# A change to a kernel

A Trainium2 kernel in raw Bass. Each change is traced through the code before it is run; then its result is given, and at the end why.

## The inputs

From the reference program:

~~~python
D_MODEL = 1024
BATCH = 1
SEQ = 256
DEPTH = 1
N_HEADS_ATTN = 8
HEAD_DIM = 64
D_ATTN = N_HEADS_ATTN * HEAD_DIM
Q_BLOCK = 128
D_SSM = D_MODEL // 2
SSM_GROUP = 16
N_SSM_GROUPS = D_SSM // SSM_GROUP
SSM_STATE = 64
DT_MIN = 1e-3
DT_MAX = 1e-1
N_EXPERT_GROUPS = 4
EXPERTS_PER_GROUP = 8
N_EXPERTS = N_EXPERT_GROUPS * EXPERTS_PER_GROUP
TOP_K = 2
D_EXPERT = D_MODEL // 4
D_IN_PROJ = 3 * D_ATTN + N_HEADS_ATTN + D_SSM + 2 * D_MODEL
EPS = 1e-6
NEG_INF = -1e30
DEPTH_2 = 2
N_MIXERS = 2
MEM_LEN = 256
MEM_HEADS = 4
MEM_WIDTH = MEM_HEADS * HEAD_DIM
MIX_WIDTH = D_MODEL - MEM_WIDTH
CONV_WIDTH = 31
MOBA_HEADS = MIX_WIDTH // HEAD_DIM
MOBA_BLOCK = 256
MOBA_TOPK = 3
Q_CHUNK = 64
N_GROUPS = 4
EXPERT_TOPK = 2
D_EXPERT_2 = 512
LN_EPS = 1e-5
DEEPNORM_ALPHA = (2 * DEPTH_2) ** 0.25
DEEPNORM_BETA = (8 * DEPTH_2) ** -0.25
N_CONV_LAYERS = (DEPTH_2 + 1) // 2
N_MOBA_LAYERS = DEPTH_2 // 2
_drawn_inputs = setup_inputs
def setup_inputs(seed=0):
    out = dict(first_inputs(seed))
    for name, value in second_inputs(seed + 1).items():
        if name != "x":
            out[name + "_2"] = value
    return out
def setup_inputs(seed=0):
    import zlib
    import numpy as np
    out = dict(_drawn_inputs(seed))
    spreads = {}
    factors = {'norm_mix_g': 3.116,
     'q_norm_g': 8.0,
     'k_norm_g': 5.363,
     'ssm_A_re': 64.0,
     'ssm_B_re': 3.074,
     'ssm_C_re': 2.871,
     'b_router_group': 12.714,
     'b_router_expert': 14.719,
     'conv_dw_b_2': 5.36,
     'conv_ln_g_2': 74.06,
     'conv_ln_b_2': 71.112,
     'b_rg_2': 7.703,
     'b_re_2': 21.683,
     'norm_ffn_g': 3.304}
    for name, (base, spread) in spreads.items():
        noise = np.random.default_rng([zlib.crc32(name.encode()), seed]).standard_normal(out[name].shape)
        drawn = base * np.exp(spread * noise) if base else spread * noise
        out[name] = __import__('jax').numpy.asarray(drawn.astype(out[name].dtype))
    for name, factor in factors.items():
        out[name] = (out[name] * factor).astype(out[name].dtype)
    return out
~~~

## The kernel

This version passes the check below. Parts that the changes do not touch are left out, as marked.

~~~python
from contextlib import ExitStack
import numpy as np
import concourse.bass as bass
from concourse import mybir
ALU = mybir.AluOpType
ACT = mybir.ActivationFunctionType
AX = mybir.AxisListType
F32 = mybir.dt.float32
I32 = mybir.dt.int32
P = 128
D = 1024
KD = D // P
T = 256
TH = T // P
HD = 64
NE, NG, EPG = 32, 4, 8
NR = NG + NE
TOP_K = 2
CAP = 64
PAIRS = NE // 2
# ... lines 21 to 23 left out
NQ = 4
# ... lines 25 to 27 left out
MIX = 768
MT = MIX // P
PAD = TAPS - 1
SLOT = 4096
NSLOT = 6
NBUF = 4
ALPHA = (2 * 2) ** 0.25
# ... lines 35 to 46 left out
NVEC = _n
# ... lines 48 to 55 left out
def _build(ctx, nc, ins, out):
# ... lines 57 to 59 left out
    def flag(name):
        if name not in sems:
            sems[name] = ctx.enter_context(nc.semaphore(name))
        return sems[name]
    ring = sb("ring", [P, NSLOT, SLOT])
    x_sb = sb("x_sb", [P, TH, D])
    xT = sb("xT", [P, KD, T])
    ident = sb("ident", [P, P])
    ones = sb("ones", [P, P])
    before = sb("before", [P, P])
# ... lines 70 to 72 left out
    vec = sb("vec", [P, NVEC])
    rows = sb("rows", [P, 2, D])
# ... lines 75 to 94 left out
    qk_tok = at(2048, TH, 1024)
# ... lines 96 to 99 left out
    y_ssm = at(6144, NQ, T)
# ... lines 101 to 122 left out
    xh = at(0, TH, D)
    S = at(2048, 2, TH, 2 * CAP)
    Sw = at(2560, 2, TH, 2 * CAP)
    SwT = at(3072, T)
    xg = at(3328, 2, KD, 2 * CAP)
    sg = at(5376, 512)
    hT = at(5888, 4, 2 * CAP)
    og = at(6400, D)
    rt = at(7424, 4096)
    rank = at(11520, TH, NE + 2)
    wcomb = at(11588, TH, NE + 2)
    sel = at(11656, TH, NE)
    hh = at(11720, 512)
# ... lines 136 to 140 left out
    gain = rows[:, 0, :]
    mem_tok = at(9216, TH, D)
    memT = at(13312, KD, T)
# ... lines 144 to 150 left out
    rms_r = small[:, 2:4]
    ln_r = small[:, 4:6]
# ... lines 153 to 158 left out
    bn6 = small[:, 128:152].rearrange("p (a b c) -> p a b c", a=2, b=2)
    bn2 = small[:, 152:156].rearrange("p (a b) -> p a b", a=2)
# ... lines 161 to 174 left out
    psum = ctx.enter_context(nc.psum_tensor("psum", [P, 8, 512], F32))
    bank_full = [flag(f"bank_full{b}") for b in range(8)]
    bank_free = [flag(f"bank_free{b}") for b in range(8)]
    plan, uses = {}, [0] * 8
    def use(name, bank):
        plan[name] = (bank, uses[bank])
        uses[bank] += 1
    turn = [0]
    def use2(*name):
        use(name, turn[0] % 2)
        turn[0] += 1
    def plan_attention(name, heads):
        for n in range(2 * heads):
            use((name, "score", n), 2 + n % 2)
# ... lines 189 to 197 stand in the diff
    for q in range(NQ):
        for b in range(2, 6):
            use(("bu", q, b), b)
        use(("y", q), 6 + q % 2)
    for w in "qk":
        for th in range(TH):
            use2(w, th)
    use2("f")
    for th in range(TH):
# ... lines 207 to 209 left out
        for th in range(TH):
# ... lines 211 to 220 left out
    plan_turn("memT")
    for n in range(4):
        use2("res1", n)
    use2("memk")
    for th in range(TH):
# ... lines 226 to 236 stand in the diff
    use2("mean")
    use2("var")
    plan_attention("at2", 4)
    for n in range(4):
# ... lines 241 to 247 stand in the diff
        use2("mk", n)
    for th in range(TH):
        use2("mv0", th)
    for th in range(TH):
        use2("mv1", th)
# ... lines 253 to 259 left out
    def open_bank(pe, *name):
        b, m = plan[name]
        if m:
            pe.wait_ge(bank_free[b], m)
# ... lines 264 to 266 left out
    def full(eng, *name):
        b, m = plan[name]
        eng.wait_ge(bank_full[b], m + 1)
        return psum[:, b, :]
    def read_out(ins, *name):
        ins.then_inc(bank_free[plan[name][0]], 1)
    def evacuated(eng, *name):
        b, m = plan[name]
        eng.wait_ge(bank_free[b], m + 1)
# ... lines 276 to 284 left out
    used = [flag(f"used{s}") for s in range(2 * NSLOT)]
    loads, moe_uses = [0] * (2 * NSLOT), [0] * (2 * NSLOT)
    holder = [None] * NSLOT
    where, moe_loads, moe_used, moe_after = {}, {}, {}, {}
# ... lines 289 to 301 left out
    def load_chunk(sp, c):
# ... lines 303 to 305 left out
        else:
            for half in range(2):
                if prior[half]:
                    sp.wait_ge(used[2 * s + half], prior[half] + SEED)
        sp.dma_start(ring[:, s, :], ins["stream"][CHUNKS.index(c)]).then_inc(loaded[2 * s], 16)
# ... lines 311 to 314 left out
    def moe_slots(e, u):
        if e == "e1":
            return [(6 * u + w, 1, 0) for w in range(6)]
        return [(2 * w, 2, u) for w in range(6)]
# ... lines 319 to 330 stand in the diff
        "pool": ["ident", "masks", "zeros", "powers"]}
    finished = {who: flag(who + "_finished") for who in milestones}
# ... lines 333 to 337 left out
    def after(eng, who, name):
        eng.wait_ge(finished[who], milestones[who].index(name) + 1)
# ... lines 340 to 343 left out
    SEED = 1
    def moe_wait(eng, e, name, value):
        eng.wait_ge(flag("moe_" + name), value + ((int(e[1]) - 1) * per_layer[name] + SEED))
# ... lines 347 to 354 left out
    def _(sp):
        sp.dma_start(x_sb[:, :, :], ins["x"].rearrange("(h p) d -> p h d", p=P)).then_inc(flag("x_loaded"), 16)
        sp.dma_start(vec[:, :], ins["vec"]).then_inc(small_sem, 16)
        sp.dma_start(wf[:, :, :], ins["wf"]).then_inc(small_sem, 16)
        sp.dma_start(brow[:, :], ins["brow"].partition_broadcast(P)).then_inc(small_sem, 16)
        load_chunk(sp, STREAM[0][0])
        for c_ in range(2):
            sp.dma_start(b_blk[:, c_, :, :], ins["b_blk"][c_]).then_inc(flag("b_loaded"), 16)
        sp.dma_start(wr[:, :, :], ins["wr"][0]).then_inc(flag("router_w"), 16)
        for c in STREAM[0][1:]:
            load_chunk(sp, c)
        for part, e in enumerate(("e1", "e2", "e3")):
# ... lines 367 to 369 left out
            def load_pair(u, pair, i):
                for w, (hs, per, at_u) in enumerate(moe_slots(e, u)):
                    sp.wait_ge(used[hs], i * per + (base[hs] + at_u + SEED))
                    load_expert(w, hs, pair)
            def load_expert(w, hs, pair):
                expert = pair * 2 + w % 2
                sp.dma_start(moe_view(e, hs), ins[e + ("_gate", "_up", "_down")[w // 2]][expert, :, :]).then_inc(loaded[hs], 16)
            for w in ((0, 1, 2, 3, 4, 5) if part < 2 else (1, 2, 3, 4, 0, 5)):
                hs = moe_slots(e, 0)[w][0]
# ... lines 379 to 386 left out
            with sp.If(n > 0):
                with sp.Fori(0, n) as k:
                    expert = sp.value_load(ovf[0:1, bass.ds(k + NOVF, 1)], min_val=0, max_val=NE - 1)
                    for w, name in enumerate(("_gate", "_up", "_down")):
                        hs, per, _ = moe_slots(e, 0)[2 * w]
                        sp.wait_ge(used[hs], moe_used[e][hs] + 8 * per + SEED)
                        sp.wait_ge(flag(e + "_ovf_pe"), k * OVF_PE + (0, 2, 2, 4)[w + 1])
                        sp.dma_start(moe_view(e, hs), ins[e + name][expert, :, :]).then_inc(flag(e + f"_ovf_loaded{w}"), 16)
                sp.wait_ge(flag("moe_sum_ready"), int(e[1]))
# ... lines 396 to 404 stand in the diff
        n = [0]
        def step(ins_):
            n[0] += 1
            ins_.then_inc(made, 1)
            po.wait_ge(made, n[0])
        step(po.memset(ident[:, :], 0.0))
        step(po.affine_select(out=ident[:, :], in_=ident[:, :], compare_op=ALU.not_equal, fill=1.0, base=0,
                              pattern=[[-1, P]], channel_multiplier=1))
# ... lines 413 to 415 left out
        step(po.affine_select(out=before[:, :], in_=before[:, :], compare_op=ALU.is_gt, fill=0.0, base=0,
                              pattern=[[1, P]], channel_multiplier=-1))
# ... lines 418 to 427 left out
        step(po.affine_select(out=head_sel, in_=head_sel, compare_op=ALU.is_equal, fill=0.0, base=0,
                              pattern=[[-1, 8], [0, P]], channel_multiplier=1))
# ... lines 430 to 454 left out
    def _(pe):
        mm = pe.matmul
        for name in per_layer:
            pe.sem_inc(flag("moe_" + name), SEED)
        for s in used:
# ... lines 460 to 468 stand in the diff
                close_bank(last, name, n)
        def wait_T(name):
            for n in range(4):
                evacuated(pe, name, n)
        def to_T(w, cols, name, rhs, done=None, first=0, K=KD):
# ... lines 474 to 479 left out
        def to_tok(w, c0, c1, name, th, lhs, k0=0, K=KD, start=True, stop=True, close=True):
# ... lines 481 to 520 left out
        def residual(name, chunks, lhs):
            w = [chunk(pe, c, D) for c in chunks]
            for n in range(4):
                th, hf = n // 2, n % 2
                to_tok(w[0], hf * 512, hf * 512 + 512, (name, n), th, lhs, 0, 4, True, False, False)
                to_tok(w[1], hf * 512, hf * 512 + 512, (name, n), th, lhs, 4, 4, False, True, True)
        def moe(e, tok):
# ... lines 528 to 542 stand in the diff
            mm(psum[:, b, NE:2 * NE], ones[:, :], sel[:, 0, :], start=True, stop=False)
            mm(psum[:, b, NE:2 * NE], before[:, :], sel[:, 1, :], start=False, stop=True)
# ... lines 545 to 565 stand in the diff
                        return i * (2 * per) + (u * per + k)
                    slots = moe_slots(e, u)
                    views = [moe_view(e, s[0]) for s in slots]
                    def arrived(w):
                        hs, per, at_u = slots[w]
                        pe.wait_ge(loaded[hs], i * (16 * per) + 16 * (lbase[hs] + at_u + 1))
                    moe_wait(pe, e, "xgA", c(1))
                    moe_wait(pe, e, "xgB", c(1))
                    for g in range(2):
                        if g == 0:
                            moe_wait(pe, e, "hT", c(0))
                        else:
                            moe_wait(pe, e, "SwT", c(0))
# ... lines 579 to 581 left out
                        for k in range(KD):
                            for x in range(2):
                                last = mm(psum[x * CAP:(x + 1) * CAP, 5 + g, 0:FW], xg[:, u, k, x * CAP:(x + 1) * CAP], wv[x][:, k, :],
                                          start=(k == 0), stop=(k == KD - 1))
                                if k == KD - 1:
                                    last.then_inc(used[slots[2 * g + x][0]], 1)
                    moe_wait(pe, e, "S", c(4, 2))
                    moe_wait(pe, e, "outA", c(0))
                    gather(1 - u, 0)
                    moe_wait(pe, e, "h", c(1))
# ... lines 592 to 594 left out
                    moe_wait(pe, e, "outB", c(0))
# ... lines 596 to 599 left out
                    moe_wait(pe, e, "hT", c(1))
# ... lines 601 to 603 left out
                    for half in range(2):
                        moe_wait(pe, e, ("xgA", "xgB")[half], c(2))
                        for f in range(F):
                            for x in range(2):
                                last = mm(psum[x * CAP:(x + 1) * CAP, (4, 7)[half], :], hT[:, f, x * CAP:(x + 1) * CAP],
                                          wv[x][:, f, half * 512:(half + 1) * 512], start=(f == 0), stop=(f == F - 1))
                                if half and f == F - 1:
                                    last.then_inc(used[slots[4 + x][0]], 1)
                        if half == 0:
                            last.then_inc(flag("moe_down"), 1)
                    moe_wait(pe, e, "SwT", c(1))
                    moe_wait(pe, e, "outA", c(1))
                    for half in range(2):
                        if half:
                            moe_wait(pe, e, "outB", c(1))
                        for th in range(TH):
                            last = mm(psum[:, 2 * th + half, :], SwT[:, th * P:(th + 1) * P], og[:, half * 512:(half + 1) * 512],
                                      start=False, stop=False, skip_group_check=True)
                    last.then_inc(flag("moe_scattered"), 1)
# ... lines 623 to 628 stand in the diff
                    pe.wait_ge(ovv, k_ * OVF_VEC + 2)
                    for half, b in enumerate((4, 7)):
                        for k in range(4):
                            for th in range(TH):
                                mm(psum[:, b, k * CAP:(k + 1) * CAP], tok[:, th, (4 * half + k) * P:(4 * half + k + 1) * P],
# ... lines 634 to 663 left out
            moe_wait(pe, e, "scattered", PAIRS)
# ... lines 665 to 668 left out
        wait_T("hT")
# ... lines 670 to 708 left out
        for th in range(TH):
# ... lines 710 to 752 left out
        pe.wait_ge(flag("gelu"), NQ)
# ... lines 754 to 764 left out
        turn_to_T("memT", mem_tok)
        pe.wait_ge(flag("mixed"), 4)
        residual("res1", ("wo0", "wo1"), mixedT)
        wait_T("memT")
        w = chunk(pe, "memkv", 512)
# ... lines 770 to 779 stand in the diff
                w = chunk(pe, f"c{n // 2}", 512)
            to_T(w, (2 * (n % 2), 2 * (n % 2) + 1), ("conv", n), xT)
        w = chunk(pe, "c3", 512)
        to_T(w, (0, 1), ("qm2",), xT)
        evacuated(pe, "qm2")
# ... lines 785 to 794 left out
        after(pe, "vec", "conv_sq")
        channel_sums("var", sq)
        attention("at2", 4, qz2, lambda h: mem_k[:, h // 2, :], lambda s, h: mem_v[:, s, h * HD:(h + 1) * HD], False)
        for p in range(2):
# ... lines 799 to 808 stand in the diff
        to_T(w, (2, 3), ("mq", 1), xT)
        w = chunk(pe, "m1", 512)
        to_T(w, (0, 1), ("mq", 2), xT)
        to_T(w, (2, 3), ("mk", 0), xT)
# ... lines 813 to 816 left out
        for th in range(TH):
            to_tok(w, 0, 512, ("mv0", th), th, xT)
        w = chunk(pe, "m4", 512)
        for th in range(TH):
# ... lines 821 to 825 left out
        for th in range(TH):
            evacuated(pe, "mv0", th)
            evacuated(pe, "mv1", th)
        evacuated(pe, "qm3")
        attention("at3", 12, qz3, lambda h: kT3[:, h // 2, :], lambda s, h: v3[:, s, h * HD:(h + 1) * HD], True)
        attention("at3m", 4, qz3m, lambda h: mem_k[:, h // 2, :], lambda s, h: mem_v[:, s, h * HD:(h + 1) * HD], False)
        for p in range(6):
            evacuated(pe, "at3", "pv", p)
# ... lines 834 to 840 stand in the diff
        act = ac.activation
        chain = flag("act_chain")
        n_chain = [0]
        def step(ins_):
            n_chain[0] += 1
            ins_.then_inc(chain, 1)
            ac.wait_ge(chain, n_chain[0])
        def copy_out(name, dst, src):
            read_out(act(dst, src, ACT.Copy), *name)
        def attention(name, heads, out_T):
# ... lines 851 to 854 left out
            for n in range(N + LAG + 1):
                if n < N:
                    W = width(n)
                    attn_wait(ac, name, "logits", n + 1)
                    act(P_buf[:, n % NBUF, 0:W], P_buf[:, n % NBUF, 0:W], ACT.Exp, bias=nmax(n), accum_out=psums(n)).then_inc(flag("attn_exp"), 1)
                m = n - LAG
                if 0 <= m < N:
                    W = width(m)
# ... lines 863 to 865 left out
                if m >= 0 and m % 4 == 3:
                    p = m // 4
                    src = full(ac, name, "pv", p)
                    copy_out((name, "pv", p), out_T[:, p, :], src[:, 0:T])
        def moe(e):
            F = 2 if e == "e1" else 4
# ... lines 872 to 877 stand in the diff
            after(ac, "vec", e + "_d21")
            step(act(r_p2, r_d21, ACT.Exp))
            finish(ac, "act", e + "_p2")
            if e != "e3":
# ... lines 882 to 888 stand in the diff
                        return i * (2 * per) + (u * per + k)
                    hs, per, at_u = moe_slots(e, u)[1]
                    ac.wait_ge(used[hs], i * per + (moe_used[e][hs] + at_u + 1 + SEED))
                    act(sg[:, 0:FW], psum[:, 5, 0:FW], ACT.Silu).then_inc(flag("moe_silu"), 1)
                    moe_wait(ac, e, "gathA", c(2))
                    gathered(1 - u)
                    moe_wait(ac, e, "T", c(1))
# ... lines 896 to 901 stand in the diff
                    ac.wait_ge(flag(e + "_ovf_pe"), k_ * OVF_PE + (OVF_PE + 2))
                    act(sg[0:CAP, 0:FW], psum[0:CAP, 5, 0:FW], ACT.Silu).then_inc(flag(e + "_ovf_silu"), 1)
        def rms_norm(squares, got, ready):
            for th in range(TH):
                step(act(squares, x_sb[:, th, :], ACT.Square, accum_out=rms_ms[:, th:th + 1]))
            finish(ac, "act", got + "_sq")
            after(ac, "vec", got + "_ms")
            step(act(rms_r, rms_r, ACT.Sqrt))
# ... lines 910 to 915 stand in the diff
        after(ac, "vec", "ssm_adt")
        step(act(s_mag, s_adt, ACT.Exp))
        finish(ac, "act", "ssm_mag")
        after(ac, "vec", "ssm_angle")
# ... lines 920 to 928 left out
        step(act(f_e, f_abs, ACT.Exp, scale=-1.0))
        step(act(f_l, f_e, ACT.Ln, bias=1.0))
        finish(ac, "act", "f_ln")
        for th in range(TH):
# ... lines 933 to 941 left out
        ac.dma_start(gain, ins["rows"][0:1, :].partition_broadcast(P)).then_inc(flag("gain_loaded"), 16)
# ... lines 943 to 946 left out
        after(ac, "vec", "x1")
        rms_norm(junk, "x1", None)
        src = full(ac, "memk")
        copy_out(("memk",), mem_k[:, :, :], src.rearrange("p (a t) -> p a t", a=2))
        for th in range(TH):
# ... lines 952 to 957 stand in the diff
                after(ac, "vec", f"glu_in{n - 2}")
            step(act(gatez[:, n % 2, :], psum[:, plan[("conv", n)][0], T:2 * T], ACT.Sigmoid))
            finish(ac, "act", f"conv_gate{n}")
        after(ac, "vec", "conv_var")
# ... lines 962 to 967 left out
        def layer_norm(name):
            after(ac, "vec", name + "_var")
            step(act(ln_r, ln_r, ACT.Sqrt))
            finish(ac, "act", name + "_std")
        def load_rows(a):
            for r in range(2):
                ac.dma_start(rows[:, r, :], ins["rows"][a + r:a + r + 1, :].partition_broadcast(P)).then_inc(flag(f"rows{a}"), 16)
        load_rows(1)
        layer_norm("ln21")
        after(ac, "vec", "e2_tok")
# ... lines 978 to 983 stand in the diff
        for th in range(TH):
            src = full(ac, "mv0", th)
            copy_out(("mv0", th), v3[:, th, 0:512], src)
        for th in range(TH):
            src = full(ac, "mv1", th)
# ... lines 989 to 998 left out
    def _(ve):
        chain = flag("vec_chain")
        n_chain = [0]
        tt, ts, stt = ve.tensor_tensor, ve.tensor_scalar, ve.scalar_tensor_tensor
        def step(ins_):
            n_chain[0] += 1
            ins_.then_inc(chain, 1)
            ve.wait_ge(chain, n_chain[0])
        def counted(ins_):
            n_chain[0] += 1
            ins_.then_inc(chain, 1)
            return n_chain[0]
        def tell(name):
            finish(ve, "vec", name)
# ... lines 1013 to 1016 left out
        def rows_over(a, n):
            return a.unsqueeze(1).broadcast_to([P, n, a.shape[1]])
# ... lines 1019 to 1024 stand in the diff
                    read_out(ve.tensor_copy(dst, src), name, n)
                else:
                    read_out(tt(dst, src, over(scale[:, 4 * kk:4 * kk + 4], P, 4, P), ALU.mult), name, n)
        def split_heads(name, dst, src, j0, s1, s2=None):
# ... lines 1029 to 1037 left out
        def attention(name, heads, op, scalar, causal):
# ... lines 1039 to 1042 left out
            for n in range(N + 1):
                if n < N:
# ... lines 1045 to 1048 left out
                    dst = P_buf[:, n % NBUF, 0:W]
# ... lines 1050 to 1054 left out
                    evacuated(ve, name, "score", n)
                    ve.tensor_reduce(nmax(n), dst, AX.X, ALU.max, negate=True).then_inc(flag("attn_logits"), 1)
                if n >= 1:
                    m = n - 1
                    h, th, W = unit(m)
# ... lines 1060 to 1108 stand in the diff
            step(ve.tensor_reduce(r_gmax, r_L[:, :, 0:NG], AX.X, ALU.max))
            step(tt(r_gd, r_L[:, :, 0:NG], over(r_gmax, P, TH, NG), ALU.subtract))
            tell(e + "_gd")
            def first_max(x, top, eq, cand, first, onehot, n):
# ... lines 1113 to 1145 left out
            read_out(ve.tensor_copy(r_cnt, src[:, 2 * NE:3 * NE]), e + "rank")
            def one_hot(par, j):
                s4 = S[:, par, :, :].rearrange("p h (x c) -> p h x c", x=2)
                sw4 = Sw[:, par, :, :].rearrange("p h (x c) -> p h x c", x=2)
                ids = col_id[:, 0:CAP].unsqueeze(1).unsqueeze(1).broadcast_to([P, TH, 2, CAP])
                tt(s4, ids, over(rank[:, :, bass.ds(j * 2, 2)], P, TH, 2, CAP), ALU.is_equal).then_inc(flag("moe_S"), 1)
                moe_wait(ve, e, "S", j * 2 + 1)
                tt(sw4, s4, over(wcomb[:, :, bass.ds(j * 2, 2)], P, TH, 2, CAP), ALU.mult).then_inc(flag("moe_S"), 1)
            def gathered(par):
                ve.tensor_copy(xg[:, par, 4:8, :], psum[:, 7, :].rearrange("p (k c) -> p k c", k=4)).then_inc(flag("moe_xgB"), 1)
# ... lines 1156 to 1161 stand in the diff
                step(ve.tensor_copy(r_expert[:, p, :], col_id[:, 0:NE]))
                step(ts(rank3[:, :, p, :], rank[:, :, 0:NE], -float((p + 1) * CAP), None, ALU.add))
# ... lines 1164 to 1169 left out
            step(tt(item_eq, rows_over(r_pos, NOVF), over(col_id[:, 1:1 + NOVF], P, NOVF, EXTRA * NE), ALU.is_equal))
            step(tt(item_t, item_eq, rows_over(col_id[:, :], NOVF), ALU.mult))
            step(ve.tensor_reduce(r_list[:, 0:NOVF], item_t, AX.X, ALU.add))
            step(tt(item_t, item_eq, rows_over(expert_flat, NOVF), ALU.mult))
# ... lines 1174 to 1195 stand in the diff
                moe_wait(ve, e, "scattered", PAIRS)
                with ve.Fori(0, n) as k_:
                    item = ve.value_load(ovf[0:1, bass.ds(k_, 1)], min_val=0, max_val=EXTRA * NE - 1)
                    ve.wait_ge(ovp, k_ * OVF_PE + OVF_PE)
                    s3, sw3 = S[:, 0, :, 0:CAP], Sw[:, 0, :, 0:CAP]
                    rank_flat, w_flat = (a.rearrange("p h a b -> p h (a b)")[:, :, bass.ds(item, 1)].broadcast_to([P, TH, CAP])
                                         for a in (rank3, wcomb3))
                    tt(s3, rows_over(col_id[:, 0:CAP], TH), rank_flat, ALU.is_equal).then_inc(ovv, 1)
# ... lines 1204 to 1208 left out
                    ve.tensor_copy(SwT[0:CAP, :], psum[0:CAP, 6, 0:T]).then_inc(ovv, 1)
                    ve.wait_ge(flag(e + "_ovf_silu"), k_ + 1)
                    tt(hh[0:CAP, 0:FW], sg[0:CAP, 0:FW], psum[0:CAP, 6, 0:FW], ALU.mult).then_inc(ovv, 1)
                    ve.wait_ge(ovp, k_ * OVF_PE + (OVF_PE + 3))
                    ve.tensor_copy(hT[:, 0:F, 0:CAP], psum[:, 5, 0:FW].rearrange("p (f c) -> p f c", f=F)[:, :, 0:CAP]).then_inc(ovv, 1)
                    ve.wait_ge(ovp, k_ * OVF_PE + (OVF_PE + 4))
                    for half, b in enumerate((4, 7)):
                        ve.tensor_copy(og[0:CAP, half * 512:(half + 1) * 512], psum[0:CAP, b, :]).then_inc(ovv, 1)
# ... lines 1217 to 1225 left out
        step(stt(out=sc(7), in0=sc(6), scalar=-TWO_PI_HI, in1=s_th, op0=ALU.mult, op1=ALU.add))
        step(stt(out=sc(7), in0=sc(6), scalar=-TWO_PI_LO, in1=sc(7), op0=ALU.mult, op1=ALU.add))
        step(ts(sc(5), sc(7), SIN_MAX, -SIN_MAX, ALU.min, ALU.max))
        step(stt(out=sc(6), in0=sc(5), scalar=-1.0, in1=sc(5), op0=ALU.mult, op1=ALU.min))
# ... lines 1230 to 1233 left out
        for k in range(LEVELS):
# ... lines 1235 to 1237 left out
            ve.wait_ge(chain, n)
# ... lines 1239 to 1260 left out
        for c_ in range(2):
# ... lines 1262 to 1273 left out
            ve.wait_ge(chain, n)
        carry = ssm_s[:, 12:16, 0:4]
        def ssm_states(q):
# ... lines 1277 to 1282 left out
            for half in range(2):
# ... lines 1284 to 1290 left out
                ve.wait_ge(chain, n0)
                counted(tt(w_[:, 0, :, :], tmp[:, 0, :, :], zs[:, 0, :, :], ALU.add))
                ve.wait_ge(chain, n1)
                step(tt(w_[:, 1, :, :], tmp[:, 1, :, :], zs[:, 1, :, :], ALU.subtract))
                if half:
                    for b in range(2, 6):
                        ve.sem_inc(bank_free[b], 1)
# ... lines 1298 to 1302 left out
                ve.wait_ge(chain, n)
# ... lines 1304 to 1306 left out
                ve.wait_ge(chain, n0)
                counted(tt(w_[:, 0, :, :], tmp[:, 0, :, :], w_[:, 0, :, :], ALU.subtract))
                ve.wait_ge(chain, n1)
# ... lines 1310 to 1335 left out
        for th in range(TH):
# ... lines 1337 to 1340 left out
        src = full(ve, "f")[:, 0:16].rearrange("p (a h) -> p a h", a=2)
# ... lines 1342 to 1344 left out
        step(stt(out=f_abs, in0=f_raw, scalar=-1.0, in1=f_raw, op0=ALU.mult, op1=ALU.max))
# ... lines 1346 to 1348 left out
        for th in range(TH):
# ... lines 1350 to 1355 left out
        step(stt(out=lf_pos, in0=f_raw, scalar=0.0, in1=f_l, op0=ALU.min, op1=ALU.subtract))
# ... lines 1357 to 1360 left out
        for th in range(TH):
            src = full(ve, "qT", th).rearrange("p (j t) -> p j t", j=4)
            split_heads(("qT", th), qz1[:, :, th * P:(th + 1) * P], src, 0, V("qg"), HD ** -0.5)
        for th in range(TH):
# ... lines 1365 to 1367 left out
        src = full(ve, "F")
# ... lines 1369 to 1380 left out
        for n in range(4):
            src = full(ve, "pa", n).rearrange("p (a t) -> p a t", a=2)
            read_out(tt(mixedT[:, 2 * n:2 * n + 2, :], src, gates[:, 2 * n:2 * n + 2, :], ALU.mult), "pa", n)
            src = full(ve, "ps", n).rearrange("p (a t) -> p a t", a=2)
            read_out(tt(mix_tmp, src, gates[:, 8 + 2 * n:10 + 2 * n, :], ALU.mult), "ps", n)
            evacuated(ve, "pa", n)
            evacuated(ve, "ps", n)
# ... lines 1388 to 1402 stand in the diff
        for n in range(MT):
            after(ve, "act", f"conv_gate{n}")
            src = full(ve, "conv", n)
# ... lines 1406 to 1408 left out
        src = full(ve, "qm2").rearrange("p (a t) -> p a t", a=2)
# ... lines 1410 to 1412 left out
        for n in range(MT):
            ts(conv[:, n, :], hpad[:, n, 0:T], dw[:, n * TAPS:n * TAPS + 1], V("dw_b")[:, n:n + 1], ALU.mult, ALU.add).then_inc(tap, 1)
        with ve.Fori(1, TAPS) as k:
            for n in range(MT):
                ve.wait_ge(tap, k * MT + (n - MT + 1))
                stt(out=conv[:, n, :], in0=hpad[:, n, bass.ds(k, T)], scalar=dw[:, bass.ds(k + n * TAPS, 1)],
                    in1=conv[:, n, :], op0=ALU.mult, op1=ALU.add).then_inc(tap, 1)
        ve.wait_ge(tap, MT * TAPS)
        tell("conv_done")
        src = full(ve, "mean")
# ... lines 1423 to 1427 left out
        src = full(ve, "var")
        read_out(ts(stat[:, 1, :], src[:, 0:T], 1.0 / MIX, 1e-5, ALU.mult, ALU.add), "var")
        evacuated(ve, "var")
        tell("conv_var")
        after(ve, "act", "conv_std")
        step(ve.reciprocal(stat[:, 1, :], stat[:, 1, :]))
# ... lines 1434 to 1446 stand in the diff
        for n in range(3):
            src = full(ve, "mq", n).rearrange("p (a t) -> p a t", a=2)
            split_heads(("mq", n), qz3, src, 2 * n, None)
        src = full(ve, "qm3").rearrange("p (a t) -> p a t", a=2)
# ... lines 1451 to 1463 stand in the diff
    w = w.reshape(k, P, c1 - c0).transpose(1, 0, 2)
    if k * (c1 - c0) < SLOT:
# ... lines 1466 to 1475 left out
def _layout(a):
# ... lines 1477 to 1520 left out
    rows = [a["norm_ffn_g"][0]]
# ... lines 1522 to 1541 left out
~~~

## The check

Each version is built for the chip and then run in the instruction-level simulator with its race detector on. The run must end, and the outputs must be finite and agree with the reference within bounds. A version can fail by a data race, a semaphore race, a deadlock, NaN or inf, wrong values, a read of memory that it has not written, or a refusal by the build. The simulator fills memory that was never written with NaN and refuses most reads of bytes that still belong to an earlier tile. The race detector takes semaphore waits and drains, with what follows from them, as order. Queue order serves between TensorE's matmuls and transposes, except in the row-tile case below; on another engine it does not order a compute instruction's write after an earlier compute instruction's read, whatever the distance. It also counts as data races, when nothing orders them, two engines on one PSUM bank and 32-partition quadrant, reads included; two matmuls from different row tiles of one tiling mode into one bank and quadrant; and two Pool instructions in which different Q7 cores both read or both write the same 16 partitions, the cores being counted from each operand's start partition. A wait on an engine's compute instruction covers its earlier compute instructions. Most reads of SBUF or PSUM bytes last written under another tensor's name are refused, padding included.

## Change 1, to the kernel above

~~~diff
--- before.py
+++ after.py
@@ -189,9 +189,9 @@
             use((name, "pt", n), 4 + n % 2)
         for p in range(heads // 2):
             use((name, "pv", p), 6 + p % 2)
-    def plan_turn(name):
+    def plan_turn(name, first=2):
         for n in range(4):
-            use2(name, n)
+            use((name, n), first + n)
     plan_turn("hT")
     for n in range(2):
         use2("u", n)
@@ -226,11 +226,11 @@
         use2("memv", th)
     def plan_moe(name):
         plan_turn(name + "xT")
-        use2(name + "logits")
-        use2(name + "rank")
+        use((name + "logits",), 6)
+        use((name + "rank",), 7)
     plan_moe("e1")
     before_moe = {"e1": list(uses)}
-    plan_turn("x2T")
+    plan_turn("x2T", 4)
     for n in range(MT):
         use2("conv", n)
     use2("qm2")
@@ -241,7 +241,7 @@
         use2("res2", n)
     plan_moe("e2")
     before_moe["e2"] = list(uses)
-    plan_turn("x3T")
+    plan_turn("x3T", 4)
     for n in range(3):
         use2("mq", n)
     for n in range(3):
@@ -319,12 +319,12 @@
     def moe_view(e, hs):
         return ring[:, hs // 2, (hs % 2) * 2048:(hs % 2) * 2048 + (2 if e == "e1" else 4) * 1024]
     def moe_steps(e):
-        return [e + n for n in ("_zero", "_gd", "_sel", "_d21", "_items")]
+        return [e + n for n in ("_tok0", "_tok", "_zero", "_gd", "_sel", "_d21", "_items")]
     milestones = {
         "vec": ["x_ms", "h_tok", "ssm_adt", "ssm_angle", "ssm_powers2", "ssm_state0", "ssm_state1", "qk_ms", "f_abs",
-                "qk_tok", "logf"] + [f"ssm_state{n}" for n in range(2, 2 * NQ)] + ["y_ssm", "x1", "x1_ms", "e1_tok"] + moe_steps("e1")
-        + ["x2"] + [f"glu_in{n}" for n in range(MT)] + ["conv_done", "conv_sq", "conv_var", "ln21_var", "e2_tok"]
-        + moe_steps("e2") + ["ln22_var", "x3", "ln31_var", "e3_tok"] + moe_steps("e3") + ["ln32_var", "x_final"],
+                "qk_tok", "logf"] + [f"ssm_state{n}" for n in range(2, 2 * NQ)] + ["y_ssm", "x1", "x1_ms"] + moe_steps("e1")
+        + ["x2_0", "x2"] + [f"glu_in{n}" for n in range(MT)] + ["conv_done", "conv_sq", "conv_var", "ln21_var"]
+        + moe_steps("e2") + ["ln22_var", "x3_0", "x3", "ln31_var"] + moe_steps("e3") + ["ln32_var", "x_final0", "x_final"],
         "act": ["x_sq", "x_rms", "ssm_dt", "ssm_mag", "ssm_sin", "qk_rms", "f_ln", "x1_sq", "x1_rms", "e1_ge", "e1_p2"]
         + [f"conv_gate{n}" for n in range(MT)] + ["conv_std", "ln21_std", "e2_ge", "e2_p2", "ln22_std", "ln31_std",
                                                   "e3_ge", "e3_p2", "ln32_std"],
@@ -396,9 +396,10 @@
             if part < 2:
                 for c in STREAM[part + 1]:
                     load_chunk(sp, c)
-        after(sp, "vec", "x_final")
-        sp.dma_start(out.rearrange("(h p) d -> p h d", p=P), x_sb[:, :, :]).then_inc(flag("stored"), 16)
-        sp.wait_ge(flag("stored"), 16)
+        for th, name in enumerate(("x_final0", "x_final")):
+            after(sp, "vec", name)
+            sp.dma_start(out[th * P:(th + 1) * P, :], x_sb[:, th, :]).then_inc(flag("stored"), 16)
+        sp.wait_ge(flag("stored"), 32)
     @block.gpsimd
     def _(po):
         made = flag("pool_made")
@@ -460,9 +461,11 @@
             pe.sem_inc(s, SEED)
         for e in ("e1", "e2", "e3"):
             pe.sem_inc(flag(e + "_ovf_pe"), OVF_PE)
-        def turn_to_T(name, src):
+        def turn_to_T(name, src, ready=None):
             for n in range(4):
                 th, kk = n // 2, n % 2
+                if ready and kk == 0:
+                    after(pe, "vec", ready[th])
                 b = open_bank(pe, name, n)
                 for k in range(4):
                     last = pe.transpose(psum[:, b, k * P:(k + 1) * P], src[:, th, (4 * kk + k) * P:(4 * kk + k + 1) * P], ident[:, :])
@@ -528,15 +531,20 @@
             F = 2 if e == "e1" else 4
             FW = F * P
             lbase = moe_loads[e]
-            turn_to_T(e + "xT", tok)
-            wait_T(e + "xT")
+            turn_to_T(e + "xT", tok, (e + "_tok0", e + "_tok"))
             pe.wait_ge(flag("router_w"), 16 * int(e[1]))
             b = open_bank(pe, e + "logits")
             for th in range(TH):
+                evacuated(pe, e + "xT", 2 * th)
+                evacuated(pe, e + "xT", 2 * th + 1)
                 for k in range(KD):
                     last = mm(psum[:, b, th * NR:(th + 1) * NR], xT[:, k, th * P:(th + 1) * P], wr[:, k, :],
                               start=(k == 0), stop=(k == KD - 1))
             close_bank(last, e + "logits")
+            after(pe, "vec", e + "_zero")
+            for b in range(4):
+                pe.wait_ge(bank_free[b], before_moe[e][b])
+                mm(psum[:, b, :], ones[:, :], og[:, 0:512], start=True, stop=False, skip_group_check=True)
             b = open_bank(pe, e + "rank")
             after(pe, "vec", e + "_sel")
             mm(psum[:, b, 0:NE], before[:, :], sel[:, 0, :], start=True, stop=True)
@@ -545,21 +553,17 @@
             mm(psum[:, b, 2 * NE:3 * NE], ones[:, :], sel[:, 0, :], start=True, stop=False)
             last = mm(psum[:, b, 2 * NE:3 * NE], ones[:, :], sel[:, 1, :], start=False, stop=True)
             close_bank(last, e + "rank")
-            for b in range(8):
+            for b in range(4, 8):
                 pe.wait_ge(bank_free[b], before_moe[e][b])
-            after(pe, "vec", e + "_zero")
-            for b in range(4):
-                mm(psum[:, b, :], ones[:, :], og[:, 0:512], start=True, stop=False, skip_group_check=True)
             def gather(par, half):
                 for k in range(4):
                     for th in range(TH):
                         last = mm(psum[:, (4, 7)[half], k * 2 * CAP:(k + 1) * 2 * CAP], tok[:, th, (4 * half + k) * P:(4 * half + k + 1) * P],
                                   S[:, par, th, :], start=(th == 0), stop=(th == TH - 1))
                 last.then_inc(flag(("moe_gathA", "moe_gathB")[half]), 1)
-            moe_wait(pe, e, "S", 2)
+            moe_wait(pe, e, "S", 1)
             gather(0, 0)
             gather(0, 1)
-            after(pe, "vec", e + "_items")
             with pe.Fori(0, 8) as i:
                 for u in range(2):
                     def c(k, per=1):
@@ -623,6 +627,7 @@
             moe_wait(pe, e, "xgA", PAIRS + 1)
             moe_wait(pe, e, "xgB", PAIRS + 1)
             ovp, ovv = flag(e + "_ovf_pe"), flag(e + "_ovf_vec")
+            after(pe, "vec", e + "_items")
             n = pe.value_load(ovf[0:1, 2 * NOVF:2 * NOVF + 1], min_val=0, max_val=NOVF)
             with pe.If(n > 0):
                 with pe.Fori(0, n) as k_:
@@ -770,10 +775,8 @@
         to_T(w, (0, 1), ("memk",), memT)
         for th in range(TH):
             to_tok(w, 256, 512, ("memv", th), th, memT)
-        after(pe, "vec", "e1_tok")
         moe("e1", xh)
-        after(pe, "vec", "x2")
-        turn_to_T("x2T", x_sb)
+        turn_to_T("x2T", x_sb, ("x2_0", "x2"))
         wait_T("x2T")
         for n in range(MT):
             if n % 2 == 0:
@@ -799,10 +802,8 @@
             evacuated(pe, "at2", "pv", p)
         pe.wait_ge(flag("conv_out"), MT)
         residual("res2", ("w2o0", "w2o1"), yT)
-        after(pe, "vec", "e2_tok")
         moe("e2", x_sb)
-        after(pe, "vec", "x3")
-        turn_to_T("x3T", x_sb)
+        turn_to_T("x3T", x_sb, ("x3_0", "x3"))
         wait_T("x3T")
         w = chunk(pe, "m0", 512)
         to_T(w, (0, 1), ("mq", 0), xT)
@@ -834,7 +835,6 @@
         for p in range(2):
             evacuated(pe, "at3m", "pv", p)
         residual("res3", ("w3o0", "w3o1"), yT)
-        after(pe, "vec", "e3_tok")
         moe("e3", x_sb)
     @block.scalar
     def _(ac):
@@ -872,6 +872,7 @@
             FW = F * P
             def gathered(par):
                 act(xg[:, par, 0:4, :], psum[:, 4, :].rearrange("p (k c) -> p k c", k=4), ACT.Copy).then_inc(flag("moe_xgA"), 1)
+            take_T(e + "xT")
             after(ac, "vec", e + "_gd")
             step(act(r_ge, r_gd, ACT.Exp))
             finish(ac, "act", e + "_ge")
@@ -882,7 +883,6 @@
                 ac.dma_start(wr[:, :, :], ins["wr"][int(e[1])]).then_inc(flag("router_w"), 16)
             moe_wait(ac, e, "gathA", 1)
             gathered(0)
-            after(ac, "vec", e + "_items")
             with ac.Fori(0, 8) as i:
                 for u in range(2):
                     def c(k, per=1):
@@ -896,6 +896,7 @@
                     act(hT[:, 0:F, :], psum[:, 5, 0:FW].rearrange("p (f c) -> p f c", f=F), ACT.Copy).then_inc(flag("moe_hT"), 1)
                     moe_wait(ac, e, "down", c(1))
                     act(og[:, 0:512], psum[:, 4, :], ACT.Copy).then_inc(flag("moe_outA"), 1)
+            after(ac, "vec", e + "_items")
             n = ac.value_load(ovf[0:1, 2 * NOVF:2 * NOVF + 1], min_val=0, max_val=NOVF)
             with ac.If(n > 0):
                 with ac.Fori(0, n) as k_:
@@ -910,6 +911,10 @@
             finish(ac, "act", got + "_rms")
         ac.wait_ge(flag("x_loaded"), 16)
         rms_norm(square_junk, "x", None)
+        def take_T(name):
+            for n in (1, 3):
+                src = full(ac, name, n).rearrange("p (k t) -> p k t", k=4)
+                copy_out((name, n), xT[:, 4:8, (n // 2) * P:(n // 2 + 1) * P], src)
         ac.wait_ge(small_sem, 16 * NSMALL)
         step(act(s_dt, V("log_dt"), ACT.Exp))
         finish(ac, "act", "ssm_dt")
@@ -952,6 +957,7 @@
             src = full(ac, "memv", th)
             copy_out(("memv", th), mem_v[:, th, :], src[:, 0:256])
         moe("e1")
+        take_T("x2T")
         for n in range(MT):
             full(ac, "conv", n)
             if n >= 2:
@@ -978,6 +984,7 @@
         load_rows(3)
         moe("e2")
         layer_norm("ln22")
+        take_T("x3T")
         for n in range(3):
             src = full(ac, "mk", n)
             copy_out(("mk", n), kT3[:, 2 * n:2 * n + 2, :], src.rearrange("p (a t) -> p a t", a=2))
@@ -1019,6 +1026,8 @@
         def take_T(name, scale=None):
             for n in range(4):
                 th, kk = n // 2, n % 2
+                if kk and name not in ("hT", "memT"):
+                    continue
                 src = full(ve, name, n).rearrange("p (k t) -> p k t", k=4)
                 dst = (memT if name == "memT" else xT)[:, 4 * kk:4 * kk + 4, th * P:(th + 1) * P]
                 if scale is None:
@@ -1060,49 +1069,62 @@
                     attn_wait(ve, name, "exp", m + 1)
                     step(ve.reciprocal(precip(m), psums(m)))
                     ts(P_buf[:, m % NBUF, 0:W], P_buf[:, m % NBUF, 0:W], precip(m), None, ALU.mult).then_inc(flag("attn_probs"), 1)
-        def residual(name, alpha):
+        def stats(n):
+            th, hf = n // 2, n % 2
+            step(ve.bn_stats(bn6[:, th, hf, :], x_sb[:, th, hf * 512:(hf + 1) * 512]))
+        def residual(name, alpha, normed):
             for n in range(4):
                 th, hf = n // 2, n % 2
                 src = full(ve, name, n)
                 dst = x_sb[:, th, hf * 512:(hf + 1) * 512]
                 read_out(stt(out=dst, in0=dst, scalar=alpha, in1=src, op0=ALU.mult, op1=ALU.add), name, n)
-            for n in range(4):
                 evacuated(ve, name, n)
-        def moe_sum(e, alpha):
+                if normed:
+                    stats(n)
+        def moe_sum(e, alpha, normed):
             ve.wait_ge(flag("moe_sum_ready"), int(e[1]))
             for n in range(4):
                 th, hf = n // 2, n % 2
                 dst = x_sb[:, th, hf * 512:(hf + 1) * 512]
                 step(stt(out=dst, in0=dst, scalar=alpha, in1=psum[:, n, :], op0=ALU.mult, op1=ALU.add))
-        def layer_norm(name, a):
+                if normed:
+                    stats(n)
+                elif hf:
+                    tell(("x2_0", "x2")[th])
+        def layer_norm(name, a, results):
             for th in range(TH):
-                for hf in range(2):
-                    step(ve.bn_stats(bn6[:, th, hf, :], x_sb[:, th, hf * 512:(hf + 1) * 512]))
-                step(ve.bn_aggr(bn2[:, th, :], bn6[:, th, :, :]))
+                n = counted(ve.bn_aggr(bn2[:, th, :], bn6[:, th, :, :]))
+            ve.wait_ge(chain, n)
             step(ts(ln_r, bn2[:, :, 1], 1e-5, None, ALU.add))
             tell(name + "_var")
             after(ve, "act", name + "_std")
             step(ve.reciprocal(ln_r, ln_r))
+            ve.wait_ge(flag(f"rows{a}"), 32)
             for th in range(TH):
-                step(ts(x_sb[:, th, :], x_sb[:, th, :], bn2[:, th, 0:1], ln_r[:, th:th + 1], ALU.subtract, ALU.mult))
-            ve.wait_ge(flag(f"rows{a}"), 32)
-            step(tt(x_sb[:, :, :], x_sb[:, :, :], rows_over(rows[:, 0, :], TH), ALU.mult))
-            step(tt(x_sb[:, :, :], x_sb[:, :, :], rows_over(rows[:, 1, :], TH), ALU.add))
-        def rms_norm(name, dst):
+                xh_ = x_sb[:, th, :]
+                step(stt(out=xh_, in0=xh_, scalar=bn2[:, th, 0:1], in1=rows[:, 0, :], op0=ALU.subtract, op1=ALU.mult))
+                step(stt(out=xh_, in0=xh_, scalar=ln_r[:, th:th + 1], in1=rows[:, 1, :], op0=ALU.mult, op1=ALU.add))
+                tell(results[th])
+        def rms_norm(name, dst, by=None, results=None):
             after(ve, "act", name + "_sq")
             step(ts(rms_r, rms_ms, 1.0 / D, 1e-6, ALU.mult, ALU.add))
             tell(name + "_ms")
             after(ve, "act", name + "_rms")
             step(ve.reciprocal(rms_r, rms_r))
             for th in range(TH):
-                step(ts(dst[:, th, :], x_sb[:, th, :], rms_r[:, th:th + 1], None, ALU.mult))
+                r_ = rms_r[:, th:th + 1]
+                if by is None:
+                    step(ts(dst[:, th, :], x_sb[:, th, :], r_, None, ALU.mult))
+                else:
+                    step(stt(out=dst[:, th, :], in0=x_sb[:, th, :], scalar=r_, in1=by, op0=ALU.mult, op1=ALU.mult))
+                    tell(results[th])
         def moe(e):
             F = 2 if e == "e1" else 4
             FW = F * P
             n_e = int(e[1]) - 1
-            take_T(e + "xT")
             step(ve.memset(og[:, 0:512], 0.0))
             tell(e + "_zero")
+            take_T(e + "xT")
             src = full(ve, e + "logits")[:, 0:TH * NR].rearrange("p (h n) -> p h n", h=TH)
             read_out(tt(r_L, src, rows_over(brow[:, 8 + n_e * NR:8 + (n_e + 1) * NR], TH), ALU.add), e + "logits")
             evacuated(ve, e + "logits")
@@ -1156,6 +1178,20 @@
             one_hot(0, 0)
             moe_wait(ve, e, "gathB", 1)
             gathered(0)
+            def pair_(u, pair, i):
+                one_hot(1 - u, pair + 1)
+                hs, per, at_u = moe_slots(e, u)[3]
+                ve.wait_ge(used[hs], i * per + (moe_used[e][hs] + at_u + 1 + SEED))
+                moe_wait(ve, e, "silu", pair + 1)
+                tt(hh[:, 0:FW], sg[:, 0:FW], psum[:, 6, 0:FW], ALU.mult).then_inc(flag("moe_h"), 1)
+                moe_wait(ve, e, "gathB", pair + 2)
+                gathered(1 - u)
+                moe_wait(ve, e, "Sw", pair + 1)
+                ve.tensor_copy(SwT[:, :], psum[:, 6, 0:T]).then_inc(flag("moe_SwT"), 1)
+                hs, per, at_u = moe_slots(e, u)[5]
+                ve.wait_ge(used[hs], i * per + (moe_used[e][hs] + at_u + 1 + SEED))
+                ve.tensor_copy(og[:, 512:1024], psum[:, 7, :]).then_inc(flag("moe_outB"), 1)
+            pair_(0, 0, 0)
             evacuated(ve, e + "rank")
             for p in range(EXTRA):
                 step(ts(r_over[:, p, :], r_cnt, float((p + 1) * CAP), None, ALU.is_gt))
@@ -1174,22 +1210,10 @@
             step(ve.tensor_reduce(r_list[:, NOVF:2 * NOVF], item_t, AX.X, ALU.add))
             step(ve.tensor_copy(ovf[:, 0:2 * NOVF + 1], r_list[:, 0:2 * NOVF + 1]))
             tell(e + "_items")
-            with ve.Fori(0, 8) as i:
-                for u in range(2):
-                    def c(k, per=1):
-                        return i * (2 * per) + (u * per + k)
-                    one_hot(1 - u, c(1))
-                    hs, per, at_u = moe_slots(e, u)[3]
-                    ve.wait_ge(used[hs], i * per + (moe_used[e][hs] + at_u + 1 + SEED))
-                    moe_wait(ve, e, "silu", c(1))
-                    tt(hh[:, 0:FW], sg[:, 0:FW], psum[:, 6, 0:FW], ALU.mult).then_inc(flag("moe_h"), 1)
-                    moe_wait(ve, e, "gathB", c(2))
-                    gathered(1 - u)
-                    moe_wait(ve, e, "Sw", c(1))
-                    ve.tensor_copy(SwT[:, :], psum[:, 6, 0:T]).then_inc(flag("moe_SwT"), 1)
-                    hs, per, at_u = moe_slots(e, u)[5]
-                    ve.wait_ge(used[hs], i * per + (moe_used[e][hs] + at_u + 1 + SEED))
-                    ve.tensor_copy(og[:, 512:1024], psum[:, 7, :]).then_inc(flag("moe_outB"), 1)
+            with ve.Fori(0, PAIRS // 2 - 1) as i:
+                pair_(1, i * 2 + 1, i)
+                pair_(0, i * 2 + 2, i + 1)
+            pair_(1, PAIRS - 1, PAIRS // 2 - 1)
             ovp, ovv = flag(e + "_ovf_pe"), flag(e + "_ovf_vec")
             n = ve.value_load(ovf[0:1, 2 * NOVF:2 * NOVF + 1], min_val=0, max_val=NOVF)
             with ve.If(n > 0):
@@ -1388,15 +1412,12 @@
             tt(mixedT[:, 2 * n:2 * n + 2, :], mixedT[:, 2 * n:2 * n + 2, :], mix_tmp, ALU.add).then_inc(flag("mixed"), 1)
             ve.wait_ge(flag("mixed"), n + 1)
         take_T("memT")
-        residual("res1", 1.0)
+        residual("res1", 1.0, False)
         tell("x1")
-        rms_norm("x1", xh)
         ve.wait_ge(flag("gain_loaded"), 16)
-        step(tt(xh, xh, rows_over(gain, TH), ALU.mult))
-        tell("e1_tok")
+        rms_norm("x1", xh, gain, ("e1_tok0", "e1_tok"))
         moe("e1")
-        moe_sum("e1", 1.0)
-        tell("x2")
+        moe_sum("e1", 1.0, False)
         take_T("x2T")
         step(ve.memset(hpad, 0.0))
         step(ve.memset(qz2, 0.0))
@@ -1434,13 +1455,11 @@
         for n in range(MT):
             tt(conv[:, n, :], conv[:, n, :], stat[:, 1, :], ALU.mult).then_inc(flag("conv_norm"), 1)
         attention("at2", 4, ALU.mult, lambda h, th: HD ** -0.5, False)
-        residual("res2", ALPHA)
-        layer_norm("ln21", 1)
-        tell("e2_tok")
+        residual("res2", ALPHA, True)
+        layer_norm("ln21", 1, ("e2_tok0", "e2_tok"))
         moe("e2")
-        moe_sum("e2", ALPHA)
-        layer_norm("ln22", 3)
-        tell("x3")
+        moe_sum("e2", ALPHA, True)
+        layer_norm("ln22", 3, ("x3_0", "x3"))
         take_T("x3T")
         step(ve.memset(qz3, 0.0))
         step(ve.memset(qz3m, 0.0))
@@ -1451,13 +1470,11 @@
         split_heads(("qm3",), qz3m, src, 0, None)
         attention("at3", 12, ALU.mult, lambda h, th: HD ** -0.5, True)
         attention("at3m", 4, ALU.mult, lambda h, th: HD ** -0.5, False)
-        residual("res3", ALPHA)
-        layer_norm("ln31", 5)
-        tell("e3_tok")
+        residual("res3", ALPHA, True)
+        layer_norm("ln31", 5, ("e3_tok0", "e3_tok"))
         moe("e3")
-        moe_sum("e3", ALPHA)
-        layer_norm("ln32", 7)
-        tell("x_final")
+        moe_sum("e3", ALPHA, True)
+        layer_norm("ln32", 7, ("x_final0", "x_final"))
 def _tiles(w, c0, c1, slot=True):
     w = w[:, c0:c1]
     k = w.shape[0] // P
~~~

### Trace

1. Hunks in order.
 - `plan_turn` gives turn n to bank `first + n` (2..5 by default). Logits move to bank 6 and rank to bank 7; x2T and x3T take banks 4..7.
 - Milestones gain `_tok0`, `x2_0`, `x3_0` and `x_final0`.
 - SP stores the output in two halves, with `stored` reaching 32.
 - PE: `turn_to_T` waits per half; the zero matmuls into banks 0..3 come before rank; S is awaited at 1 instead of 2; the `_items` wait moves after the pair loop.
 - ACT takes turns 1 and 3, and its `_items` wait moves after the loop.
 - DVE: `bn_stats` is fused into residual and `moe_sum`; the norms use two `stt` per half; the og memset precedes `take_T`; pair 0 is peeled ahead of the items work, leaving 7 trips and a tail.

2. Plan parity. The six turns each dropped four `use2` calls and the three logits/rank pairs two each, all even numbers, so `turn[0] % 2` is unchanged for the remaining names. Keys still match: `use((name + "logits",), 6)` is what `open_bank(pe, e + "logits")` looks up.

3. Milestone order against the DVE program. For e1: `x1`, `x1_ms`, `e1_tok0`, `e1_tok`, `e1_zero`, `e1_gd`. Then `x2_0`, `x2`; later `ln21_var`, `e2_tok0`, `e2_tok`, `e2_zero`; and at the end `ln32_var`, `x_final0`, `x_final`. The list has the same order, so every `index + 1` agrees.

4. Can the xT turns deadlock? PE transposes half 0 after `e1_tok0` and half 1 after `e1_tok`, both told by DVE before it enters `moe`. DVE empties n=0,2 (banks 2,4) and ACT n=1,3 (banks 3,5). ACT first copies memk and memv, whose matmuls precede `moe("e1", xh)` on PE. In e2, ACT waits for `e2_tok` and then takes its turns. No cycle appears. Python closure order is also good: `take_T` is defined on ACT before `moe("e1")` is called.

5. Logits reading xT: for th=0 PE waits on turns 0 and 1, for th=1 on 2 and 3, which covers k 0..3 (DVE) and k 4..7 (ACT). Overwriting xT is safe because a turn's `bank_full` comes from a later PE instruction than the former xT readers.

6. Different engines now free one bank at different uses (bank 3 by ACT here, others elsewhere). Could a wait be met by the wrong increment? Each next use passes `pe.wait_ge(bank_free[b], m)` before its matmul, so increments on one bank are serial.

7. Zero matmuls. They wait for `_zero` and for `before_moe[e][b]`, b=0..3. Banks 2 and 3 hold xT turns 0 and 1, already evacuated; banks 0 and 1 hold residual or memk/memv results, all counted. og memset earlier: in e1, y_ssm (6144..7168) overlaps og (6400..6912). PE's y_ssm readers precede res1, and DVE has waited on res1 banks, so the reads are over. In e2 and e3 the residual's `full` waits cover PE's earlier reads in the same way. ACT's later og writes follow `moe_down`, which follows the zero matmuls.

8. Rank in bank 7, logits in bank 6, then gather into banks 4 and 7. PE waits `bank_free[4..7]` at `before_moe`, snapshotted after `plan_moe`, so rank's use in bank 7 is included. The matching `read_out` is on the r_cnt copy, issued before `one_hot(0, 0)`. DVE does not hold it back behind pair 0; only its own `evacuated` wait moved. No collision and no cycle.

9. S at 1: the first `tt` writes `s4` and increments S to 1; `gather(0, ...)` reads only `S[:, 0]`. Sw's write is the second increment. The first SwT matmul comes after `moe_wait(pe, e, "S", c(4, 2))`, i.e. 4. Sound.

10. Peeled pairs. `pair_(0,0,0)`: one_hot(1,1) takes S to 4, silu 1, gathB 2, Sw 1. Loop i=0: pair 1 builds one_hot(0,2), pair 2 builds one_hot(1,3) with `i + 1` = 1 for the used count. i=3: pairs 7 and 8. i=6: pairs 13 and 14. Tail: pair 15, i=7, one_hot(0,16), columns 32..33 of NE+2=34. These equal the old `c(k)` values, 16 pairs in all. S ends at 34. PE and ACT keep 8 trips of two; the counts meet.

11. Does pair 0 need anything that waits for `_items`? PE and ACT wait for it only after their loops. SP's wait, if any, is in left-out lines, but pair 0's six weight loads stand before the value load there, and later pairs do not hold pair 0. No cycle on the printed lines.

12. Items work now overlaps ACT and PE loop traffic. Are its scratch tiles apart from sg, hT, og, hh and xg? `rt` is 7424..11520; xg, sg, hT and og end at 7424 and hh starts at 11720. The views r_*, item_* and rank3 are defined in left-out lines; nothing printed puts them outside rt. rank and wcomb are only read by the printed items steps. The `ovf` read still follows `_items`, and the next layer's ovf write follows ACT and PE work that DVE awaits.

13. x2T in banks 4..7, which MoE used without `bank_free`. Could ACT or DVE still be reading them? PE waited for outA, outB, SwT, hT and xgA/xgB to their last counts before the last scatter or the loop's end. In overflow, DVE waits for the silu count and its copies raise `ovv`; some PE waits there are left out. Then `x2_0` follows two of DVE's sums. While PE writes bank 4, DVE reads banks 2 and 3: different banks. x3T comes after the whole `moe_sum`.

14. Half tokens. PE transposes or SP stores `x_sb[:, 0, :]` while DVE writes `x_sb[:, 1, :]`: disjoint. The full 32 on `stored` is awaited, which is what the Trainium skill asks of DMA completion: only full counts mean landed.

15. Norm arithmetic: `(x - mean) * g`, then `* rstd + b`, equals the former order up to rounding. `ve.wait_ge(flag(f"rows{a}"), 32)` precedes both. The rms form is `(x * r) * gain`, after `gain_loaded`. The pointer scalars are [P,1] and all operands start at partition 0. `stats(n)` follows `evacuated` or a `step`, so x_sb is complete; the two `bn_aggr` are followed by a chain wait on the second, covering the first. moe_sum tells `x2_0` and `x2` only for e1, the only un-normed call.

16. DVE's hpad memset now follows turn 2's `full` instead of turn 3's. The MoE arena's PE readers precede `moe_sum_ready`, which DVE has awaited; ACT's loop accesses were awaited by PE earlier.

17. No fault survives. The riskiest new access is the gather into bank 7 just after rank, closed by `pe.wait_ge(bank_free[b], before_moe[e][b])` over `range(4, 8)`; the next is the items scratch beside the loops, whose addresses are left out. The forecast is a pass.

Verdict before the run: it passes the check (chance of passing: 84 in 100).

### Result

The version passed the check.

## Why change 1 passed

A near version failed with a data race:

~~~text
PsumBankConflict: PSUM bank conflict (core 0): PE WRITE(psum) and the earlier DVE READ(psum) both use PSUM bank 2, partitions 0-31, and nothing orders them: the earlier instruction is DVE instruction #530 and engine PE is only synchronized with DVE instructions through #529.
[cut]
~~~

From that version to this one:

~~~diff
--- before.py
+++ after.py
@@ -190,7 +190,7 @@
         for p in range(heads // 2):
             use((name, "pv", p), 6 + p % 2)
-    def plan_turn(name):
+    def plan_turn(name, first=2):
         for n in range(4):
-            use((name, n), 2 + n)
+            use((name, n), first + n)
     plan_turn("hT")
     for n in range(2):
@@ -231,5 +231,5 @@
     plan_moe("e1")
     before_moe = {"e1": list(uses)}
-    plan_turn("x2T")
+    plan_turn("x2T", 4)
     for n in range(MT):
         use2("conv", n)
@@ -242,5 +242,5 @@
     plan_moe("e2")
     before_moe["e2"] = list(uses)
-    plan_turn("x3T")
+    plan_turn("x3T", 4)
     for n in range(3):
         use2("mq", n)
~~~

The tightest place is the x2 hand-over after `moe("e1")`. `moe_sum` calls `tell(("x2_0", "x2")[th])` after each half, so `x2_0` is told after the sums over banks 0 and 1, while those reading `psum[:, n, :]` for n=2 and 3 are still to come. These reads go through `step`, which increments only the DVE chain and never `bank_free`, so `open_bank` cannot protect banks 2 and 3.

PE transposes the first half once `after(pe, "vec", ready[th])` sees `x2_0`. What keeps this right is `plan_turn("x2T", 4)` with `use((name, n), first + n)`: turns 0 and 1 write banks 4 and 5, and turns 2 and 3 write banks 6 and 7 only after `x2`.

The near version had `use((name, n), 2 + n)`, so x2T's turn 0 wrote bank 2. Its message reports that conflict: PE writes bank 2, DVE #530 read it, and PE is synchronized only through #529. The message does not name the pair, but only the banks of x2T and x3T differ, and x3T's turns wait for `x3_0`, told after all four sums; so #530 is the n=2 sum of `moe_sum("e1", 1.0, False)`. The deciding rule, two engines on one PSUM bank and 32-partition quadrant need an order, is in the Trainium skill's PSUM page and in the message.

On a chip. No chip run of this version is shown, and a pass in the simulator leaves that open.

The trace in hindsight. The forecast was right. Step 13 decided it: while PE writes bank 4, DVE reads banks 2 and 3; the near run supports exactly that separation. Step 17 ranked the gather into bank 7 as riskiest, which is not where the near version broke.

False: step 2, "The six turns". There are seven: hT, memT, x2T, x3T and one in each of the three MoE layers the same step counts. The drop stays even, so parity holds. Step 1 is too broad in "the norms use two `stt` per half": only `layer_norm` does; `rms_norm` uses one, as step 15 has it.

Step 12 rested on left-out addresses, step 11 partly on left-out SP lines, and step 13 partly on left-out overflow waits. The pass settles these for the simulator only as far as this run executed them.

To carry over. When a milestone is split so that PE starts on the first half early, list the PSUM banks the other engine still reads for the second half, and check that the early writes use other banks or wait for a semaphore count that shows those reads complete.
